# A change to a kernel

A Trainium2 kernel in Tile for eight cores. Each change is traced through the code before it is run; then its result is given, and at the end why.

## The inputs

From the reference program:

~~~python
D_MODEL = 1024
BATCH = 1
SEQ = 1024
DEPTH = 1
N_ATT_HEADS = 8
ATT_HEAD_DIM = 64
ATT_WIDTH = N_ATT_HEADS * ATT_HEAD_DIM
KV_LATENT = 128
IDX_HEADS = 4
IDX_DIM = 64
TOPK_MAX = 256
Q_BLOCK = 128
N_MLP_GROUPS = 8
MLP_GROUP_DIM = 64
MLP_WIDTH = N_MLP_GROUPS * MLP_GROUP_DIM
CHUNK = 128
MIX_WIDTH = ATT_WIDTH + MLP_WIDTH
D_FF = 2816
DEEPNORM_ALPHA = float((2 * DEPTH) ** 0.25)
DEEPNORM_BETA = float((8 * DEPTH) ** -0.25)
LN_EPS = 1e-5
IN_COLS = ATT_WIDTH + KV_LATENT + IDX_HEADS * IDX_DIM + IDX_DIM + IDX_HEADS + 2 * MLP_WIDTH
SPLITS = tuple(np.cumsum([ATT_WIDTH, KV_LATENT, IDX_HEADS * IDX_DIM, IDX_DIM, IDX_HEADS]).tolist())
kernel_name = "hybrid_dsa_gmlp_macaron_deepnorm"
_first_inputs = setup_float32
_narrow_inputs = setup_float32
~~~

The reference program's inputs, by name, type and shape, before any split over the cores:

~~~text
x: bfloat16 [1, 1024, 1024]
ffn1_w1: bfloat16 [1, 1024, 2816]
ffn1_w3: bfloat16 [1, 1024, 2816]
ffn1_w2: bfloat16 [1, 2816, 1024]
ln1_g: bfloat16 [1, 1024]
ln1_b: bfloat16 [1, 1024]
w_in: bfloat16 [1, 1024, 1988]
kv_norm_g: bfloat16 [1, 128]
w_uk: bfloat16 [1, 8, 128, 64]
w_uv: bfloat16 [1, 8, 128, 64]
gmlp_ln_g: bfloat16 [1, 512]
gmlp_ln_b: bfloat16 [1, 512]
gmlp_ws: bfloat16 [1, 8, 128, 128]
gmlp_bs: bfloat16 [1, 8, 128]
w_out: bfloat16 [1, 1024, 1024]
ln2_g: bfloat16 [1, 1024]
ln2_b: bfloat16 [1, 1024]
ffn2_w1: bfloat16 [1, 1024, 2816]
ffn2_w3: bfloat16 [1, 1024, 2816]
ffn2_w2: bfloat16 [1, 2816, 1024]
ln3_g: bfloat16 [1, 1024]
ln3_b: bfloat16 [1, 1024]
~~~

## The kernel

This version passes the check below.

~~~python
import numpy as np
from concourse import mybir
import concourse.bass as bass
from concourse.libnrt import PhysicalAddress, get_dma_mask_from_physical, logical_to_physical_core_id
F32 = mybir.dt.float32
F16 = mybir.dt.float16
BF = mybir.dt.bfloat16
A = mybir.AluOpType
AF = mybir.ActivationFunctionType
POOL = mybir.EngineType.Pool
GROUP = [list(range(8))]
ALPHA = 2.0 ** 0.25
EPS = 1e-5
NIT = 12
BIG = 16384.0
TIE = 2.0 ** -12
S1 = 16.0
S2 = 64.0
SM = 16.0 * ALPHA
def input_shard_spec():
    return {
        "x": (None, ("core_a", "core_b"), None),
        "ffn1_w1": (None, None, "hbm"),
        "ffn1_w3": (None, None, "hbm"),
        "ffn1_w2": (None, "hbm", None),
    }
def kernel(tc, ins, outs):
    nc = tc.nc
    V, S, G, PE, SP = nc.vector, nc.scalar, nc.gpsimd, nc.tensor, nc.sync
    x = ins["x"][0]
    from contextlib import ExitStack
    with ExitStack() as es:
        C = es.enter_context(tc.sbuf_pool(name="const", bufs=1))
        W = es.enter_context(tc.sbuf_pool(name="wts", bufs=11))
        B = es.enter_context(tc.sbuf_pool(name="work", bufs=1))
        R2 = es.enter_context(tc.sbuf_pool(name="rot", bufs=2))
        P1 = es.enter_context(tc.psum_pool(name="one", bufs=4))
        P2 = es.enter_context(tc.psum_pool(name="two", bufs=2))
        def one(dt=F32, shape=(128, 512)):
            return P1.tile(list(shape), dt, name="one", tag="one")
        def two():
            return P2.tile([128, 1024], F32, name="two", tag="two")
        def chunk():
            return W.tile([128, 4096], BF, name="wchunk", tag="wchunk")
        def after(inst, dep):
            tc.add_manual_dep(inst.ins, dep.ins.name, mybir.DependencyInfo(mybir.DependencyClass.Sync, mybir.DependencyReason.DATA),
                              reason="keep the exchange's DMA window clear")
        rbuf = [C.tile([128, 512], F32, name="rbuf%d" % i) for i in range(2)]
        ki_all = C.tile([128, 8, 128], F16, name="ki_all")
        c_all = C.tile([128, 8, 256], F16, name="c_all")
        OUT = ((0, 384), (384, 384), (768, 256))
        yP = [C.tile([128, 8, n], BF, name="yP%d" % a) for a, n in OUT]
        cc = es.enter_context(tc.collective(
            replica_groups=GROUP,
            shared_outs=[rbuf[0][:], rbuf[1][:], ki_all[:], c_all[:]] + [y[:] for y in yP], sems=7))
        es.enter_context(tc.manual_schedule())
        zb = C.tile([128, 512], BF, name="zb")
        V.memset(zb[:], 0.0)
        xin = B.tile([128, 2048], BF, name="xin", tag="u")
        for i in range(2):
            SP.dma_start(out=xin[:, i * 1024:(i + 1) * 1024], in_=x[i * 128:(i + 1) * 128, :])
        w1v = ins["ffn1_w1"][0].rearrange("(k p) f -> p k f", p=128)
        w3v = ins["ffn1_w3"][0].rearrange("(k p) f -> p k f", p=128)
        w2v = ins["ffn1_w2"][0].rearrange("(t p) d -> p t d", p=128)
        NF1 = 11
        w1c, w3c, w2c = [], [], []
        for c0 in range(0, NF1, 4):
            n = min(4, NF1 - c0)
            t1, t3 = chunk(), chunk()
            v1 = t1[:].rearrange("p (k f) -> p k f", k=8)
            v3 = t3[:].rearrange("p (k f) -> p k f", k=8)
            step = 2 if c0 == 0 else n
            for s in range(0, n, step):
                m = min(step, n - s)
                a, b = (c0 + s) * 128, (c0 + s + m) * 128
                ks = 4 if (c0, s) == (0, 0) else 8
                for v, wv in ((v1, w1v), (v3, w3v)):
                    for k0 in range(0, 8, ks):
                        SP.dma_start(out=v[:, k0:k0 + ks, s * 128:(s + m) * 128], in_=wv[:, k0:k0 + ks, a:b])
            w1c.append(v1)
            w3c.append(v3)
        lnb = {}
        for nm in ("ln1_b", "ln2_b"):
            lnb[nm] = C.tile([8, 128], BF, name="rows_" + nm)
            SP.dma_start(out=lnb[nm][:], in_=ins[nm][0].rearrange("(k p) -> k p", p=128))
        wuk_n = C.tile([128, 8, 64], BF, name="wuk_n")
        SP.dma_start(out=wuk_n[:], in_=ins["w_uk"][0].rearrange("h c d -> c h d"))
        ws_n = C.tile([128, 8, 128], BF, name="ws_n")
        SP.dma_start(out=ws_n[:], in_=ins["gmlp_ws"][0].rearrange("g t s -> t g s"))
        for c0 in range(0, NF1, 4):
            n = min(4, NF1 - c0)
            t = chunk()
            v = t[:].rearrange("p (t d) -> p t d", t=4)
            SP.dma_start(out=v[:, 0:n, :], in_=w2v[:, c0:c0 + n, :])
            w2c.append(v)
        def bc_tile(nm, n):
            t = C.tile([128, n], BF, name="bc_" + nm, tag="bc_" + nm.replace("ln3", "ln1"))
            i = SP.dma_start(out=t[:], in_=ins[nm].broadcast_to([128, n]))
            return t, i
        win = ins["w_in"][0].rearrange("(k p) f -> p k f", p=128)
        def load_win(a, b):
            t = chunk()
            v = t[:].rearrange("p (k f) -> p k f", k=8)
            return v, SP.dma_start(out=v[:, :, 0:b - a], in_=win[:, :, a:b])
        wI, _ = load_win(512, 964)
        kvg, _ = bc_tile("kv_norm_g", 128)
        ones_h = C.tile([128, 128], F16, name="ones_h")
        idh = C.tile([128, 128], F16, name="idh")
        idb = C.tile([128, 128], BF, name="idb")
        G.memset(ones_h[:], 1.0)
        G.affine_select(out=idh[:], in_=ones_h[:], pattern=[[-1, 128]], base=0, channel_multiplier=1,
                        compare_op=A.is_equal, fill=0.0)
        V.tensor_copy(idb[:], idh[:])
        gpid = G.partition_id()
        tab = nc.inline_tensor(np.arange(1024, dtype=np.float32).reshape(1024, 1), name="qpos_table")
        qpos = C.tile([128, 1], F32, name="qpos")
        G.dma_start(out=qpos[:], in_=tab[bass.ds(gpid * 128, 128), :])
        jj = B.tile([128, 1024], F32, name="jj", tag="t4a")
        G.iota(jj[:], pattern=[[1, 1024]], base=0, channel_multiplier=0, allow_small_or_imprecise_dtypes=True)
        bsel = C.tile([8, 512], BF, name="bsel")
        G.memset(bsel[:], 1.0)
        G.affine_select(out=bsel[:], in_=bsel[:], pattern=[[1, 512]], base=0, channel_multiplier=-64,
                        compare_op=A.is_ge, fill=0.0)
        G.affine_select(out=bsel[:], in_=bsel[:], pattern=[[-1, 512]], base=63, channel_multiplier=64,
                        compare_op=A.is_ge, fill=0.0)
        rsel = C.tile([8, 1024], BF, name="rsel")
        G.memset(rsel[:], 1.0)
        G.affine_select(out=rsel[:], in_=rsel[:], pattern=[[1, 1024]], base=0, channel_multiplier=-128,
                        compare_op=A.is_ge, fill=0.0)
        G.affine_select(out=rsel[:], in_=rsel[:], pattern=[[-1, 1024]], base=127, channel_multiplier=128,
                        compare_op=A.is_ge, fill=0.0)
        idr = C.tile([128, 128], F16, name="idr")
        V.tensor_scalar(out=idr[:], in0=idh[:], scalar1=ALPHA / SM, scalar2=None, op0=A.mult)
        mhalf = C.tile([128, 1], F32, name="mhalf")
        V.memset(mhalf[:], -0.5)
        dum = C.tile([128, 1], F32, name="dum")
        def warm(n, rhs=None):
            d = one()
            for _ in range(n):
                PE.matmul(d[:], lhsT=idb[:], rhs=zb[:] if rhs is None else rhs, start=True, stop=True)
        first = [two()[:, 0:512] for _ in range(2)]
        for i in range(4):
            for t in first:
                PE.matmul(t, lhsT=zb[:, 0:128], rhs=zb[:], start=(i == 0), stop=False)
        S.activation(out=dum[:], in_=mhalf[:], func=AF.Silu)
        xT = yP[0][:].rearrange("p a b -> p (a b)")[:, 0:2048].rearrange("p (a b) -> p a b", a=8)
        for i in range(2):
            for hf in range(2):
                pt = one(BF, (128, 1024))
                for j in range(4):
                    k = hf * 4 + j
                    PE.transpose(pt[:, j * 128:(j + 1) * 128], xin[:, i * 1024 + k * 128:i * 1024 + (k + 1) * 128], idb[:])
                src = pt[:, 0:512].rearrange("p (k t) -> p k t", k=4)
                dst = xT[:, hf * 4:hf * 4 + 4, i * 128:(i + 1) * 128]
                if hf == 0:
                    S.activation(out=dst, in_=src, func=AF.Copy)
                else:
                    V.tensor_copy(dst, src)
        cm = C.tile([128, 1024], F16, name="cm")
        def mask_tables():
            cmx = B.tile([128, 1024], F32, name="cmx", tag="t4b")
            V.tensor_scalar(out=cmx[:], in0=jj[:], scalar1=qpos[:], scalar2=-40000.0, op0=A.is_gt, op1=A.mult)
            V.scalar_tensor_tensor(out=cm[:], in0=jj[:], scalar=-TIE, in1=cmx[:], op0=A.mult, op1=A.add)
        ta = B.tile([128, NIT, 3], F32, name="ta")
        tb = B.tile([128, NIT + 1, 3], F32, name="tb")
        tw = B.tile([128, NIT, 2], F32, name="tw")
        z3 = B.tile([128, 3], F32, name="z3")
        zm = B.tile([128, 3], F32, name="zm")
        zw = B.tile([128, 3], F32, name="zw")
        V.memset(ta[:], 1e9)
        V.memset(z3[:], 1e9)
        LO, HI, ZW = -BIG - 64.0, BIG + 64.0, 1024 * TIE
        for j, v in enumerate((-ZW / 2 - LO / 2, HI / 2 + ZW / 2, LO / 2)):
            V.memset(zm[:, j:j + 1], v)
        for j, v in enumerate((ZW + LO, HI - ZW, -LO)):
            V.memset(zw[:, j:j + 1], v)
        for i in range(NIT):
            V.memset(tw[:, i, 0:1], 2.0 ** -(i + 1))
            V.memset(tw[:, i, 1:2], -2.0 ** -(i + 1) if i == NIT - 1 else -2.0 ** -(i + 2))
        vpar = V.partition_id() % 2
        hT = yP[1][:].bitcast(F16).rearrange("p a b -> p (a b)")[:, 0:NF1 * 256].rearrange("p (a b) -> p a b", a=NF1)
        for f0 in range(0, NF1, 2):
            n = min(2, NF1 - f0)
            pa, pb = first if f0 == 0 else (one(), one())
            for wc, ps in ((w1c, pa), (w3c, pb)):
                if f0 == 0:
                    for kh in range(2):
                        for i in range(2):
                            for j in range(2):
                                for k in range(4 * kh, 4 * kh + 4):
                                    PE.matmul(ps[:, j * 256 + i * 128:j * 256 + (i + 1) * 128],
                                              lhsT=wc[0][:, k, j * 128:(j + 1) * 128],
                                              rhs=xT[:, k, i * 128:(i + 1) * 128], start=False,
                                              stop=(kh, i, j, k) == (1, 1, 1, 7))
                    continue
                for j in range(n):
                    f = f0 + j
                    for k in range(8):
                        PE.matmul(ps[:, j * 256:(j + 1) * 256],
                                  lhsT=wc[f // 4][:, k, (f % 4) * 128:(f % 4 + 1) * 128],
                                  rhs=xT[:, k, :], start=(k == 0), stop=(k == 7))
            sl = R2.tile([128, 512], F32, name="silu", tag="p")
            w = n * 256
            S.activation(out=sl[:, :w], in_=pa[:, :w], func=AF.Silu)
            pv3, sv3 = (t[:, :w].rearrange("p (f t) -> p f t", f=n) for t in (pb, sl))
            for i in range(2):
                slot = (vpar if i == 0 else 1 - vpar) * 128
                V.scalar_tensor_tensor(out=hT[:, f0:f0 + n, bass.ds(slot, 128)], in0=pv3[:, :, i * 128:(i + 1) * 128],
                                       scalar=1.0 / S1, in1=sv3[:, :, i * 128:(i + 1) * 128], op0=A.mult, op1=A.mult)
            if f0 == 6:
                mask_tables()
        wukT = C.tile([128, 4, 128], BF, name="wukT")
        pt = one(BF, (128, 1024))
        for j in range(4):
            PE.transpose(pt[:, j * 128:(j + 1) * 128], wuk_n[:, 2 * j:2 * j + 2, :].rearrange("p a d -> p (a d)"), idb[:])
        V.tensor_copy(wukT[:].rearrange("p a b -> p (a b)"), pt[:, 0:512])
        G.affine_select(out=ws_n[:], in_=ws_n[:], pattern=[[0, 8], [-1, 128]], base=0, channel_multiplier=1,
                        compare_op=A.is_ge, fill=0.0)
        wsT = C.tile([128, 8, 128], BF, name="wsT")
        pt = one(BF, (128, 1024))
        for j in range(8):
            PE.transpose(pt[:, j * 128:(j + 1) * 128], ws_n[:, j, :], idb[:])
        V.tensor_copy(wsT[:].rearrange("p a b -> p (a b)"), pt[:])
        PIECES = ((0, 512), (512, 320), (832, 192))
        def ffn_half(y, piece, hv, wcs, nf):
            a, n = piece
            for f in range(nf):
                PE.matmul(y[:, 0:n], lhsT=hv(f),
                          rhs=wcs[f // 4][:, f % 4, a:a + n],
                          start=(f == 0), stop=(f == nf - 1))
        wki2 = C.tile([128, 8, 128], BF, name="wki2")
        for i in range(2):
            V.tensor_copy(wki2[:, :, i * 64:(i + 1) * 64], wI[:, :, 384:448])
        ysend = [B.tile([128, 512], F32, name="ysend%d" % i, tag=("t4a", "sc")[i]) for i in range(2)]
        xr = B.tile([128, 1024], F32, name="xr", tag="t4b")
        for n in range(2):
            yo = one()
            ffn_half(yo, (n * 512, 512), lambda f: hT[:, f, 128:256], w2c, NF1)
            gate0 = S.activation(out=ysend[n][:], in_=yo[:], func=AF.Copy, scale=S1 / (2 * ALPHA))
            if n == 0:
                g1, d = bc_tile("ln1_g", 1024)
                after(d, gate0)
                b1, _ = bc_tile("ln1_b", 1024)
            for arm in tc.SwitchCoreId([POOL], n=128):
                pe = PhysicalAddress.from_phys(arm.pa.phys ^ 1)
                cc.remote_dma(rbuf[n][:], ysend[n][:], remote_sem=cc.sems[5 + n], pid=pe.pnc, routing_id=pe.rid,
                              dma_engine_mask=get_dma_mask_from_physical(arm.pa.phys, pe.phys))
            cc.wait_inc(cc.sems[5 + n], 16, acquire=[rbuf[n][:]])
            V.tensor_tensor(out=xr[:, n * 512:(n + 1) * 512], in0=xin[:, bass.ds(vpar * 1024 + n * 512, 512)],
                                    in1=rbuf[n][:], op=A.add)
        wQ, d = load_win(0, 512)
        after(d, gate0)
        wZ1, _ = load_win(1476, 1988)
        bs_n = C.tile([8, 128], BF, name="bs_n")
        SP.dma_start(out=bs_n[:], in_=ins["gmlp_bs"][0])
        def residual_stats(ps, scale, res, name, pieces):
            u = B.tile([128, 1024], F32, name="u", tag="u")
            st = B.tile([128, len(ps), 6], F32, name="st_" + name)
            for i, (a, n) in enumerate(pieces):
                sl = slice(a, a + n)
                V.scalar_tensor_tensor(out=u[:, sl], in0=ps[i][:, 0:n], scalar=scale, in1=res[:, sl], op0=A.mult, op1=A.add)
                V.bn_stats(out=st[:, i, :], in_=u[:, sl])
            return u, st
        def moments(st, eps, name):
            mv = B.tile([128, 2], F32, name="mv_" + name)
            V.bn_aggr(out=mv[:], in_=st[:].rearrange("p a b -> p (a b)"))
            ve = B.tile([128, 1], F32, name="ve_" + name)
            V.tensor_scalar(out=ve[:], in0=mv[:, 1:2], scalar1=eps, scalar2=None, op0=A.add)
            rs = B.tile([128, 1], F32, name="rs_" + name)
            G.tensor_tensor(out=rs[:], in0=ve[:], in1=mhalf[:], op=A.pow)
            return mv, rs
        def shifts(rows):
            pts = []
            for q in range(4):
                pt = one()
                PE.matmul(pt[:, 0:256], lhsT=rows[:], rhs=rsel[:, q * 256:(q + 1) * 256], start=True, stop=False)
                pts.append(pt)
            return pts
        def norm_T(halves, mv, rs, g, pts):
            vs, res = [], []
            for i in range(2):
                v = B.tile([128, 512], F16, name="xn%d" % i, tag="xn%d" % i)
                V.scalar_tensor_tensor(out=v[:], in0=halves[i], scalar=mv[:, 0:1], in1=g[:, i * 512:(i + 1) * 512],
                                       op0=A.subtract, op1=A.mult)
                vs.append(v)
            dgr = B.tile([128, 128], F16, name="dgr", tag="dgr")
            S.activation(out=dgr[:], in_=idh[:], func=AF.Copy, scale=rs[:])
            for q in range(4):
                xt = B.tile([128, 2, 128], F16, name="xnT%d" % q, tag="xnT%d" % q)
                for j in range(2):
                    a = (q % 2) * 256 + j * 128
                    PE.matmul(pts[q][:, j * 128:(j + 1) * 128], lhsT=vs[q // 2][:, a:a + 128], rhs=dgr[:],
                              start=False, stop=(j == 1))
                dst = xt[:].rearrange("p a b -> p (a b)")
                if q % 2 == 0:
                    S.activation(out=dst, in_=pts[q][:, 0:256], func=AF.Copy)
                else:
                    V.tensor_copy(dst, pts[q][:, 0:256])
                res.append(xt)
            return vs, lambda k: res[k // 2][:, k % 2, :]
        yw = [one() for _ in PIECES]
        for n, pc in enumerate(PIECES):
            ffn_half(yw[n], pc, lambda f: hT[:, f, 0:128], w2c, NF1)
        warm(4)
        pts = shifts(lnb["ln1_b"])
        u1, st1 = residual_stats(yw, S1 / (2 * ALPHA), xr, "l1", PIECES)
        mv1, rs1 = moments(st1, EPS / ALPHA ** 2, "l1")
        xn1, x1T = norm_T([u1[:, 0:512], u1[:, 512:1024]], mv1, rs1, g1, pts)
        pk = one()
        for k in range(8):
            PE.matmul(pk[:, 0:128], lhsT=wki2[:, k, :], rhs=x1T(k), start=(k == 0), stop=(k == 7))
        kib = B.tile([128, 128], F16, name="kib")
        S.activation(out=kib[:], in_=pk[:, 0:128], func=AF.Copy)
        inc = cc.remote_dma_broadcast_einops(ki_all[:], kib[:], remote_sem=cc.sems[0], repeat="R p f -> S p R f")
        cc.wait_inc(cc.sems[0], inc, acquire=[ki_all[:]])
        pc = one()
        for k in range(8):
            PE.matmul(pc[:, 0:128], lhsT=x1T(k), rhs=wI[:, k, 0:128], start=(k == 0), stop=(k == 7))
        for k in range(8):
            PE.matmul(pc[:, 128:132], lhsT=x1T(k), rhs=wI[:, k, 448:452], start=(k == 0), stop=(k == 7))
        sq = B.tile([128, 128], F32, name="sq")
        ssq = B.tile([128, 1], F32, name="ssq")
        S.activation(out=sq[:], in_=pc[:, 0:128], func=AF.Square, accum_out=ssq[:])
        msq = B.tile([128, 1], F32, name="msq")
        V.tensor_scalar(out=msq[:], in0=ssq[:], scalar1=1.0 / 128, scalar2=EPS, op0=A.mult, op1=A.add)
        crs = B.tile([128, 1], F32, name="crs")
        G.tensor_tensor(out=crs[:], in0=msq[:], in1=mhalf[:], op=A.pow)
        wis = B.tile([128, 4], F32, name="wis")
        V.tensor_scalar(out=wis[:], in0=pc[:, 128:132], scalar1=0.5 / 8.0, scalar2=None, op0=A.mult)
        dg = B.tile([128, 4, 128], F16, name="dg")
        cb = B.tile([128, 256], F16, name="cb")
        V.scalar_tensor_tensor(out=cb[:, 0:128], in0=pc[:, 0:128], scalar=crs[:], in1=kvg[:], op0=A.mult, op1=A.mult)
        pq = one()
        for j in range(2):
            for k in range(8):
                PE.matmul(pq[:, j * 128:(j + 1) * 128], lhsT=wI[:, k, 128 + j * 128:256 + j * 128], rhs=x1T(k),
                          start=(k == 0), stop=(k == 7))
        acc2 = [two(), two()]
        acc = [t[:, 0:512] for t in acc2]
        def fill(n):
            for _ in range(n):
                PE.matmul(acc2[0][:, 512:1024], lhsT=idb[:], rhs=zb[:], start=True, stop=True)
        pqq = acc2[1][:, 512:1024]
        def q_part(js):
            for j in js:
                for k in range(8):
                    PE.matmul(pqq[:, j * 128:(j + 1) * 128], lhsT=wQ[:, k, j * 128:(j + 1) * 128], rhs=x1T(k),
                              start=(k == 0), stop=(k == 7))
        q_part((0,))
        pt = one(F16, (128, 1024))
        PE.transpose(pt[:, 0:128], cb[:, 0:128], idh[:])
        V.tensor_copy(cb[:, 128:256], pt[:, 0:128])
        inc = cc.remote_dma_broadcast_einops(c_all[:], cb[:], remote_sem=cc.sems[1], repeat="R p f -> S p R f")
        cc.wait_inc(cc.sems[1], inc, acquire=[c_all[:]])
        for h in range(4):
            gate3 = V.tensor_scalar(out=dg[:, h, :], in0=idh[:], scalar1=wis[:, h:h + 1], scalar2=None, op0=A.mult)
        wZ0, d = load_win(964, 1476)
        after(d, gate3)
        qiT = B.tile([128, 2, 128], F16, name="qiT")
        S.activation(out=qiT[:].rearrange("p a b -> p (a b)"), in_=pq[:, 0:256], func=AF.Copy)
        S.activation(out=dum[:], in_=mhalf[:], func=AF.Gelu_apprx_tanh)
        qT = B.tile([128, 4, 128], F16, name="qT")
        rl = [R2.tile([128, 1024], F16, name="rl%d" % h, tag=("p", "ms")[h % 2]) for h in range(4)]
        def logits(h, n, lg=None):
            lo = 64 * (h % 2)
            lg = one()[:] if lg is None else lg
            PE.matmul(lg, lhsT=qiT[lo:lo + 64, h // 2, :], rhs=ki_all[lo:lo + 64, 4 * n:4 * n + 4, :],
                      start=True, stop=True)
            if n == 0:
                S.activation(out=rl[h][:, 0:512], in_=lg, func=AF.Relu)
            else:
                V.tensor_scalar(out=rl[h][:, 512:1024], in0=lg, scalar1=0.0, scalar2=None, op0=A.max)
        def weigh(h, ns=(1, 0)):
            for n in ns:
                i = PE.matmul(acc[n], lhsT=dg[:, h, :], rhs=rl[h][:, n * 512:(n + 1) * 512],
                              start=(h == 0), stop=(h == 3))
            return i
        fill(3)
        for h, n in ((0, 0), (0, 1), (1, 0), (1, 1)):
            logits(h, n)
        logits(2, 0, acc2[0][:, 512:1024])
        logits(2, 1)
        weigh(0, (1,))
        for n in (1, 0):
            logits(3, n)
        weigh(0, (0,))
        for h in range(1, 4):
            gate2 = weigh(h)
        glg, d = bc_tile("gmlp_ln_g", 512)
        after(d, gate2)
        glb, _ = bc_tile("gmlp_ln_b", 512)
        wuv = C.tile([128, 8, 64], BF, name="wuv")
        SP.dma_start(out=wuv[:], in_=ins["w_uv"][0].rearrange("h c d -> c h d"))
        wo_v = ins["w_out"][0].rearrange("(t p) d -> p t d", p=128)
        woc = []
        for i in range(2):
            t = chunk()
            v = t[:].rearrange("p (t d) -> p t d", t=4)
            SP.dma_start(out=v[:], in_=wo_v[:, 4 * i:4 * i + 4, :])
            woc.append(v)
        g2, _ = bc_tile("ln2_g", 1024)
        b2, _ = bc_tile("ln2_b", 1024)
        NF2 = 22
        w1v = ins["ffn2_w1"][0].rearrange("(k p) f -> p k f", p=128)
        w3v = ins["ffn2_w3"][0].rearrange("(k p) f -> p k f", p=128)
        w2v = ins["ffn2_w2"][0].rearrange("(t p) d -> p t d", p=128)
        f1c, f3c, f2c = [], [], []
        for c0 in range(0, NF2, 4):
            n = min(4, NF2 - c0)
            for wv, lst in ((w1v, f1c), (w3v, f3c)):
                t = chunk()
                v = t[:].rearrange("p (k f) -> p k f", k=8)
                SP.dma_start(out=v[:, :, 0:n * 128], in_=wv[:, :, c0 * 128:(c0 + n) * 128])
                lst.append(v)
        for c0 in range(0, NF2, 4):
            n = min(4, NF2 - c0)
            t = chunk()
            v = t[:].rearrange("p (t d) -> p t d", t=4)
            SP.dma_start(out=v[:, 0:n, :], in_=w2v[:, c0:c0 + n, :])
            f2c.append(v)
        g3, _ = bc_tile("ln3_g", 1024)
        b3, _ = bc_tile("ln3_b", 1024)
        ax1 = B.tile([128, 1024], F32, name="ax1", tag="t4b")
        ax16 = B.tile([128, 1024], F16, name="ax16", tag="u")
        def residual2():
            for i in range(2):
                sl = slice(i * 512, (i + 1) * 512)
                S.activation(out=ax1[:, sl], in_=xn1[i][:], func=AF.Copy, scale=rs1[:])
                G.tensor_tensor(out=ax1[:, sl], in0=ax1[:, sl], in1=b1[:, sl], op=A.add)
        am2 = B.tile([128, 2], F32, name="am2")
        for n in (1, 0):
            V.tensor_reduce(out=am2[:, n:n + 1], in_=acc[n], op=A.max, axis=mybir.AxisListType.X,
                            apply_absolute_value=True)
        amax = B.tile([128, 1], F32, name="amax")
        V.tensor_scalar(out=amax[:], in0=am2[:, 0:1], scalar1=am2[:, 1:2], scalar2=1.0 / BIG, op0=A.max, op1=A.mult)
        V.tensor_scalar(out=amax[:], in0=amax[:], scalar1=1e-30, scalar2=None, op0=A.max)
        ainv = B.tile([128, 1], F32, name="ainv")
        V.reciprocal(out=ainv[:], in_=amax[:])
        sn = B.tile([128, 1024], F16, name="sn")
        sn1 = B.tile([128, 512], F16, name="sn1", tag="vl")
        V.scalar_tensor_tensor(out=sn[:, 0:512], in0=acc[0], scalar=ainv[:], in1=cm[:, 0:512], op0=A.mult, op1=A.add)
        S.activation(out=sn1[:], in_=acc[1], func=AF.Copy, scale=ainv[:])
        V.tensor_tensor(out=sn[:, 512:1024], in0=sn1[:], in1=cm[:, 512:1024], op=A.add)
        ug = B.tile([128, 512], F16, name="ug")
        vg = B.tile([128, 512], F32, name="vg", tag="vg")
        vn = B.tile([128, 512], F32, name="vn", tag="vn")
        vl = B.tile([128, 512], F16, name="vl", tag="vl")
        gsum = B.tile([128, 1], F32, name="gsum")
        gssq = B.tile([128, 1], F32, name="gssq")
        gnm = B.tile([128, 1], F32, name="gnm")
        gve = B.tile([128, 1], F32, name="gve")
        grs = B.tile([128, 1], F32, name="grs")
        def gate_part(dst, wz):
            pz = one()
            for k in range(8):
                PE.matmul(pz[:], lhsT=x1T(k), rhs=wz[:, k, :], start=(k == 0), stop=(k == 7))
            if dst is vg:
                S.activation(out=vg[:], in_=pz[:], func=AF.Gelu_apprx_tanh, accum_out=gsum[:])
                G.tensor_scalar(out=gnm[:], in0=gsum[:], scalar1=-1.0 / 512, scalar2=None, op0=A.mult)
                S.activation(out=vn[:], in_=vg[:], func=AF.Square, bias=gnm[:], accum_out=gssq[:])
                G.tensor_scalar(out=gve[:], in0=gssq[:], scalar1=1.0 / 512, scalar2=EPS, op0=A.mult, op1=A.add)
                G.tensor_tensor(out=grs[:], in0=gve[:], in1=mhalf[:], op=A.pow)
                G.tensor_tensor(out=gnm[:], in0=gnm[:], in1=grs[:], op=A.mult)
            else:
                S.activation(out=ug[:], in_=pz[:], func=AF.Gelu_apprx_tanh)
        gate_part(vg, wZ1)
        q_part((1, 2, 3))
        S.activation(out=qT[:].rearrange("p a b -> p (a b)"), in_=pqq, func=AF.Copy)
        pab = two()
        for h in range(8):
            lo = 64 * (h % 2)
            a = lo * 8 + (h // 2) * 128
            PE.matmul(pab[:, a:a + 128], lhsT=wukT[lo:lo + 64, h // 2, :], rhs=qT[lo:lo + 64, h // 2, :],
                      start=True, stop=True)
        S.activation(out=vn[:], in_=vg[:], func=AF.Identity, scale=grs[:], bias=gnm[:])
        G.tensor_tensor(out=vn[:], in0=vn[:], in1=glg[:], op=A.mult)
        G.tensor_tensor(out=vl[:], in0=vn[:], in1=glb[:], op=A.add)
        gate_part(ug, wZ0)
        qab = B.tile([128, 8, 128], F16, name="qab")
        S.activation(out=qab[:].rearrange("p (i r) b -> p r i b", r=2), in_=pab[:].rearrange("p (r i b) -> p r i b", r=2, i=4),
                     func=AF.Copy, scale=0.125)
        S.activation(out=dum[:], in_=mhalf[:], func=AF.Exp)
        scrs = [B.tile([128, 1024], F16, name="scr%d" % i, tag=t) for i, t in ((0, "sc"), (1, "t4a"))]
        scr = scrs[0]
        scr3 = B.tile([128, 3], F32, name="scr3")
        V.tensor_scalar(out=scr[:], in0=sn[:], scalar1=-ZW + TIE / 2, scalar2=0.0, op0=A.is_ge, op1=A.add, accum_out=z3[:, 0:1])
        V.tensor_scalar(out=scrs[1][:], in0=sn[:], scalar1=TIE / 2, scalar2=0.0, op0=A.is_ge, op1=A.add, accum_out=z3[:, 1:2])
        wid = B.tile([128, 1], F32, name="wid")
        scr3b = B.tile([128, 3], F32, name="scr3b")
        V.scalar_tensor_tensor(out=scr3[:], in0=z3[:], scalar=255.5, in1=zm[:], op0=A.is_ge, op1=A.mult,
                               accum_out=tb[:, 0, 1:2])
        V.scalar_tensor_tensor(out=scr3b[:], in0=z3[:], scalar=255.5, in1=zw[:], op0=A.is_ge, op1=A.mult, accum_out=wid[:])
        def probe(i):
            scr = scrs[i % 2]
            V.tensor_scalar(out=scr[:], in0=sn[:], scalar1=tb[:, i, 1:2], scalar2=0.0, op0=A.is_ge, op1=A.add,
                            accum_out=ta[:, i, 0:1])
            if i == 0:
                V.tensor_scalar(out=tb[:, 0:NIT, 0:3:2], in0=tw[:], scalar1=wid[:], scalar2=None, op0=A.mult)
            return V.scalar_tensor_tensor(out=scr3[:], in0=ta[:, i, :], scalar=255.5, in1=tb[:, i, :], op0=A.is_ge, op1=A.mult,
                                          accum_out=tb[:, i + 1, 1:2])
        def paced(dep, n):
            d = one()
            for j in range(n):
                i = PE.matmul(d[:], lhsT=idb[:], rhs=zb[:], start=True, stop=True)
                if j == 0:
                    after(i, dep)
        mb = B.tile([128, 1024], BF, name="mb")
        gmT = B.tile([128, 4, 128], F16, name="gmT")
        def gm_trans():
            pt = one(F16, (128, 1024))
            for j in range(4):
                PE.transpose(pt[:, j * 128:(j + 1) * 128], gm[:, j * 128:(j + 1) * 128], idh[:])
            S.activation(out=gmT[:].rearrange("p a b -> p (a b)"), in_=pt[:, 0:512], func=AF.Copy)
        rsum = B.tile([128, 8], F32, name="rsum")
        rinv = B.tile([128, 8], F32, name="rinv")
        nmx = B.tile([128, 8], F32, name="nmx")
        ss, mss, ps, pTs, pos = ({} for _ in range(5))
        def scores(h):
            s = two()
            for n in range(2):
                PE.matmul(s[:, n * 512:(n + 1) * 512], lhsT=qab[:, h, :], rhs=c_all[:, 4 * n:4 * n + 4, 128:256],
                          start=True, stop=True)
            ss[h] = s
        def maxes(h):
            rowmax(h)
            expo(h)
        def rowmax(h):
            ms = R2.tile([128, 1024], F32, name="ms", tag="ms")
            V.tensor_tensor_reduce(out=ms[:], in0=ss[h][:], in1=mb[:], op0=A.add, op1=A.min, scale=-1.0, scalar=3e38,
                                   accum_out=nmx[:, h:h + 1])
            mss[h] = ms
        def expo(h):
            p = R2.tile([128, 1024], F16, name="p", tag="p")
            S.activation(out=p[:], in_=mss[h][:], func=AF.Exp, scale=-1.0, bias=nmx[:, h:h + 1], accum_out=rsum[:, h:h + 1])
            ps[h] = p
        def part(k):
            return (0, k) if k < 3 else (1, k - 3)
        def trans(h):
            if h == 6:
                pts = [P2.tile([128, 2048], F16, name="two", tag="two") for _ in range(2)]
            else:
                pts = [one(F16, (128, 1024)), one(F16, (128, 1024))]
            for k in range(8):
                t, j = part(k)
                PE.transpose(pts[t][:, j * 128:(j + 1) * 128], ps[h][:, k * 128:(k + 1) * 128], idh[:])
            b = R2.tile([128, 640], F16, name="pTb", tag="pTb")
            a = R2.tile([128, 384], F16, name="pTa", tag="pTa")
            pTs[h] = (a, b, pts)
            trans_out(h)
        def trans_out(h):
            a, b, pts = pTs[h]
            if h == 6:
                V.tensor_copy(a[:], pts[0][:, 0:384])
            else:
                S.activation(out=a[:], in_=pts[0][:, 0:384], func=AF.Copy)
            V.tensor_copy(b[:], pts[1][:, 0:640])
        def values(h):
            if h in (0, 4, 7):
                pos[h] = (one(), h)
            else:
                pos[h] = pos[h - 1]
            po, h0 = pos[h]
            for k in range(8):
                t, j = part(k)
                PE.matmul(po[:, (h - h0) * 128:(h - h0 + 1) * 128], lhsT=c_all[:, k, 0:128],
                          rhs=pTs[h][t][:, j * 128:(j + 1) * 128], start=(k == 0), stop=(k == 7))
        oT = B.tile([128, 8, 128], F16, name="oT")
        att = B.tile([128, 512], F16, name="att")
        attT = {}
        def latent(h0, h1):
            po = pos[h0][0]
            dst, src = oT[:, h0:h1, :].rearrange("p a b -> p (a b)"), po[:, 0:(h1 - h0) * 128]
            if h0 == 4:
                V.tensor_scalar(out=dst, in0=src, scalar1=1.0 / 64, scalar2=None, op0=A.mult)
            else:
                S.activation(out=dst, in_=src, func=AF.Copy, scale=1.0 / 64)
        def uv(pa, h0, h1):
            for h in range(h0, h1):
                PE.matmul(pa[:, (h % 4) * 64:(h % 4 + 1) * 64], lhsT=oT[:, h, :], rhs=wuv[:, h, :], start=True, stop=True)
        def norm(pa, h0, h1):
            n = h1 - h0
            c0 = h0 % 4 * 64
            V.tensor_tensor(out=att[:, h0 * 64:h1 * 64].rearrange("p (h d) -> p h d", h=n),
                            in0=pa[:, c0:c0 + n * 64].rearrange("p (h d) -> p h d", h=n),
                            in1=rinv[:, h0:h1].unsqueeze(2).broadcast_to([128, n, 64]), op=A.mult)
        def recip(h0, h1):
            hs = slice(h0, h1)
            V.tensor_scalar(out=rinv[:, hs], in0=rsum[:, hs], scalar1=SM / 64, scalar2=None, op0=A.mult)
            V.reciprocal(out=rinv[:, hs], in_=rinv[:, hs])
        def turn(j0, j1, on_dve=False):
            pt = one(F16, (128, 1024))
            t = B.tile([128, (j1 - j0) * 128], F16, name="attT%d" % j0)
            for j in range(j0, j1):
                PE.transpose(pt[:, (j - j0) * 128:(j - j0 + 1) * 128], att[:, j * 128:(j + 1) * 128], idh[:])
                attT[j] = t[:, (j - j0) * 128:(j - j0 + 1) * 128]
            if on_dve:
                V.tensor_copy(t[:], pt[:, 0:(j1 - j0) * 128])
            else:
                S.activation(out=t[:], in_=pt[:, 0:(j1 - j0) * 128], func=AF.Copy)
        for i in range(NIT):
            dep = probe(i)
            if i < NIT - 1:
                paced(dep, 2)
            if i == 2:
                pv = one()
                PE.matmul(pv[:], lhsT=bs_n[:], rhs=bsel[:], start=True, stop=False)
                for g in range(8):
                    PE.matmul(pv[:, g * 64:(g + 1) * 64], lhsT=wsT[:, g, :], rhs=vl[:, g * 64:(g + 1) * 64], start=False, stop=(g == 7))
                svs = B.tile([128, 512], F32, name="svs", tag="vg")
                S.activation(out=svs[:], in_=pv[:], func=AF.Copy, scale=1.0 / SM)
                gm = B.tile([128, 512], F16, name="gm", tag="vl")
                G.tensor_tensor(out=gm[:], in0=svs[:], in1=ug[:], op=A.mult)
                residual2()
            if i == 4:
                scores(0)
                scores(1)
            if i == 5:
                gm_trans()
            if i == 7:
                for n in range(2):
                    sl = slice(n * 512, (n + 1) * 512)
                    y = one()
                    for j in range(4):
                        PE.matmul(y[:], lhsT=gmT[:, j, :], rhs=woc[1][:, j, sl], start=(j == 0), stop=(j == 3))
                    gr = B.tile([128, 512], F32, name="gr%d" % n, tag=("vn", "vg")[n])
                    S.activation(out=gr[:], in_=y[:], func=AF.Copy, scale=SM / ALPHA)
                    G.tensor_tensor(out=ax16[:, sl], in0=ax1[:, sl], in1=gr[:], op=A.add)
        V.tensor_scalar(out=mb[:], in0=sn[:], scalar1=tb[:, NIT, 1:2], scalar2=-1e30, op0=A.is_lt, op1=A.mult)
        maxes(0)
        maxes(1)
        HALVES = ((0, 512), (512, 512))
        def out_proj(j):
            for i, (a, n) in enumerate(HALVES):
                PE.matmul(ym[i], lhsT=attT[j], rhs=woc[0][:, j, a:a + n], start=False, stop=False)
        for h in range(7):
            if h + 2 < 8:
                scores(h + 2)
                rowmax(h + 2)
            trans(h)
            if h + 2 < 8:
                expo(h + 2)
            if h > 0:
                values(h - 1)
        latent(0, 4)
        values(6)
        ym = [two()[:, 0:512] for _ in HALVES]
        recip(0, 8)
        latent(4, 7)
        trans(7)
        pa = one()
        uv(pa, 0, 4)
        norm(pa, 0, 4)
        pa = one()
        uv(pa, 4, 7)
        norm(pa, 4, 7)
        PE.matmul(ym[0], lhsT=idr[:], rhs=ax16[:, 0:512], start=True, stop=False)
        values(7)
        latent(7, 8)
        turn(0, 2, on_dve=True)
        pb = one()
        uv(pb, 7, 8)
        norm(pb, 7, 8)
        PE.matmul(ym[1], lhsT=idr[:], rhs=ax16[:, 512:1024], start=True, stop=False)
        out_proj(0)
        turn(2, 4)
        out_proj(1)
        S.activation(out=dum[:], in_=mhalf[:], func=AF.Silu)
        for i, (a, n) in enumerate(HALVES):
            for j in (2, 3):
                PE.matmul(ym[i], lhsT=attT[j], rhs=woc[0][:, j, a:a + n], start=False, stop=(j == 3))
        warm(5)
        pts = shifts(lnb["ln2_b"])
        st2 = B.tile([128, 2, 6], F32, name="st_l2")
        for i in range(2):
            V.bn_stats(out=st2[:, i, :], in_=ym[i])
        mv2, rs2 = moments(st2, EPS / SM ** 2, "l2")
        xn2, x2T = norm_T(ym, mv2, rs2, g2, pts)
        ax2 = B.tile([128, 1024], F32, name="ax2", tag="t4a")
        for i in range(2):
            sl = slice(i * 512, (i + 1) * 512)
            S.activation(out=ax2[:, sl], in_=xn2[i][:], func=AF.Copy, scale=rs2[:])
            G.tensor_tensor(out=ax2[:, sl], in0=ax2[:, sl], in1=b2[:, sl], op=A.add)
        h2 = B.tile([128, NF2, 128], F16, name="h2", tag="hT")
        for f0 in range(0, NF2, 4):
            n = min(4, NF2 - f0)
            pa, pb = one(), one()
            for wc, pp in ((f1c, pa), (f3c, pb)):
                for j in range(n):
                    f = f0 + j
                    for k in range(8):
                        PE.matmul(pp[:, j * 128:(j + 1) * 128], lhsT=wc[f // 4][:, k, (f % 4) * 128:(f % 4 + 1) * 128],
                                  rhs=x2T(k), start=(k == 0), stop=(k == 7))
            sl = R2.tile([128, 512], F32, name="silu", tag="p")
            w = n * 128
            S.activation(out=sl[:, :w], in_=pa[:, :w], func=AF.Silu)
            V.scalar_tensor_tensor(out=h2[:, f0:f0 + n, :].rearrange("p f t -> p (f t)"), in0=pb[:, :w],
                                   scalar=1.0 / S2, in1=sl[:, :w], op0=A.mult, op1=A.mult)
        pid = nc.partition_id()
        PIECES = ((0, 512), (512, 384), (896, 128))
        y2 = [one() for _ in PIECES]
        for n, pc in enumerate(PIECES):
            ffn_half(y2[n], pc, lambda f: h2[:, f, :], f2c, NF2)
        u3, st3 = residual_stats(y2, S2 / (2 * ALPHA), ax2, "l3", PIECES)
        mv3, rs3 = moments(st3, EPS / ALPHA ** 2, "l3")
        vo = [B.tile([128, n], F16, name="vo%d" % i, tag=("xn0", "xn1", "vl")[i]) for i, (a, n) in enumerate(OUT)]
        yo16 = [B.tile([128, n], BF, name="yo16_%d" % i) for i, (a, n) in enumerate(OUT)]
        def centered(i):
            a, n = OUT[i]
            V.scalar_tensor_tensor(out=vo[i][:], in0=u3[:, a:a + n], scalar=mv3[:, 0:1], in1=g3[:, a:a + n],
                                   op0=A.subtract, op1=A.mult)
        def scaled(i):
            S.activation(out=vs3[i][:], in_=vo[i][:], func=AF.Copy, scale=rs3[:])
        vs3 = [B.tile([128, n], F16, name="vs3_%d" % i, tag=("vn", "mb", "qab")[i]) for i, (a, n) in enumerate(OUT)]
        for i in range(2):
            centered(i)
        for i in range(3):
            if i < 2:
                scaled(i)
        for i, ((a, n), dst) in enumerate(zip(OUT, yP)):
            if i == 1:
                centered(2)
                scaled(2)
            V.tensor_tensor(out=yo16[i][:], in0=vs3[i][:], in1=b3[:, a:a + n], op=A.add)
            for arm in tc.SwitchCoreId([POOL], n=256):
                base, me = arm.logical - arm.logical % 8, arm.logical % 8
                dp = logical_to_physical_core_id(base, arm.node_id_4)
                pe = PhysicalAddress.from_phys(dp)
                if me != 0:
                    cc.remote_dma(dst[:, me, :], yo16[i][:], remote_sem=cc.sems[2 + i], pid=pe.pnc, routing_id=pe.rid,
                                  dma_engine_mask=get_dma_mask_from_physical(arm.pa.phys, dp))
                else:
                    tot = sum(bin(get_dma_mask_from_physical(logical_to_physical_core_id(base + s, arm.node_id_4), dp)).count("1")
                              for s in range(1, 8))
                    cc.wait_inc(cc.sems[2 + i], tot, acquire=[dst[:]])
        ov = outs[0][0].rearrange("(r p) d -> p r d", p=128)
        with tc.If(pid == 0):
            for (a, n), y in zip(OUT, yo16):
                SP.dma_start(out=ov[:, 0, a:a + n], in_=y[:])
            for (a, n), dst in zip(OUT, yP):
                SP.dma_start(out=ov[:, 1:8, a:a + n], in_=dst[:, 1:8, :])
~~~

## The check

Each version is built for the chip and then run in the instruction-level simulator with its race detector on. The run must end, and the outputs must be finite and agree with the reference within bounds. A version can fail by a data race, a semaphore race, a deadlock, NaN or inf, wrong values, a read of memory that it has not written, or a refusal by the build. The simulator fills memory that was never written with NaN and refuses most reads of bytes that still belong to an earlier tile. Tile gives a tile its slot at its first write; tiles of one tag take their slots in the order in which the code first writes them, while other ready work may be reordered; a deadlock over slots is found when the kernel is built. The race detector takes semaphore waits and drains, with what follows from them, as order. Queue order serves between TensorE's matmuls and transposes, except in the row-tile case below; on another engine it does not order a compute instruction's write after an earlier compute instruction's read, whatever the distance. It also counts as data races, when nothing orders them, two engines on one PSUM bank and 32-partition quadrant, reads included; two matmuls from different row tiles of one tiling mode into one bank and quadrant; and two Pool instructions in which different Q7 cores both read or both write the same 16 partitions, the cores being counted from each operand's start partition. A wait on an engine's compute instruction covers its earlier compute instructions. Most reads of SBUF or PSUM bytes last written under another tensor's name are refused, padding included.

## Change 1, to the kernel above

~~~diff
--- before.py
+++ after.py
@@ -47,7 +47,7 @@
                               reason="keep the exchange's DMA window clear")
         rbuf = [C.tile([128, 512], F32, name="rbuf%d" % i) for i in range(2)]
         ki_all = C.tile([128, 8, 128], F16, name="ki_all")
-        c_all = C.tile([128, 8, 256], F16, name="c_all")
+        c_all = C.tile([128, 8, 128], F16, name="c_all")
         OUT = ((0, 384), (384, 384), (768, 256))
         yP = [C.tile([128, 8, n], BF, name="yP%d" % a) for a, n in OUT]
         cc = es.enter_context(tc.collective(
@@ -328,8 +328,8 @@
         wis = B.tile([128, 4], F32, name="wis")
         V.tensor_scalar(out=wis[:], in0=pc[:, 128:132], scalar1=0.5 / 8.0, scalar2=None, op0=A.mult)
         dg = B.tile([128, 4, 128], F16, name="dg")
-        cb = B.tile([128, 256], F16, name="cb")
-        V.scalar_tensor_tensor(out=cb[:, 0:128], in0=pc[:, 0:128], scalar=crs[:], in1=kvg[:], op0=A.mult, op1=A.mult)
+        cb = B.tile([128, 2, 128], F16, name="cb")
+        V.scalar_tensor_tensor(out=cb[:, 0, :], in0=pc[:, 0:128], scalar=crs[:], in1=kvg[:], op0=A.mult, op1=A.mult)
         pq = one()
         for j in range(2):
             for k in range(8):
@@ -348,9 +348,9 @@
                               start=(k == 0), stop=(k == 7))
         q_part((0,))
         pt = one(F16, (128, 1024))
-        PE.transpose(pt[:, 0:128], cb[:, 0:128], idh[:])
-        V.tensor_copy(cb[:, 128:256], pt[:, 0:128])
-        inc = cc.remote_dma_broadcast_einops(c_all[:], cb[:], remote_sem=cc.sems[1], repeat="R p f -> S p R f")
+        PE.transpose(pt[:, 0:128], cb[:, 0, :], idh[:])
+        V.tensor_copy(cb[:, 1, :], pt[:, 0:128])
+        inc = cc.remote_dma_broadcast_einops(c_all[:], cb[:, 1, :], remote_sem=cc.sems[1], repeat="R p f -> S p R f")
         cc.wait_inc(cc.sems[1], inc, acquire=[c_all[:]])
         for h in range(4):
             gate3 = V.tensor_scalar(out=dg[:, h, :], in0=idh[:], scalar1=wis[:, h:h + 1], scalar2=None, op0=A.mult)
@@ -473,12 +473,21 @@
             PE.matmul(pab[:, a:a + 128], lhsT=wukT[lo:lo + 64, h // 2, :], rhs=qT[lo:lo + 64, h // 2, :],
                       start=True, stop=True)
         S.activation(out=vn[:], in_=vg[:], func=AF.Identity, scale=grs[:], bias=gnm[:])
+        qab = B.tile([128, 8, 128], F16, name="qab")
+        S.activation(out=qab[:].rearrange("p (i r) b -> p r i b", r=2), in_=pab[:].rearrange("p (r i b) -> p r i b", r=2, i=4),
+                     func=AF.Copy, scale=0.125)
+        vbuf = [rbuf[0][:].bitcast(F16), rbuf[1][:].bitcast(F16), ki_all[:].rearrange("p a b -> p (a b)"),
+                B.tile([128, 1024], F16, name="vals")[:]]
+        vals = [vbuf[k // 2][:, (k % 2) * 512:(k % 2 + 1) * 512] for k in range(8)]
+        def head_values(ks):
+            for k in ks:
+                pv = one()
+                PE.matmul(pv[:], lhsT=c_all[:, k, :], rhs=wuv[:].rearrange("p a b -> p (a b)"), start=True, stop=True)
+                S.activation(out=vals[k], in_=pv[:], func=AF.Copy)
+        head_values((0, 1))
         G.tensor_tensor(out=vn[:], in0=vn[:], in1=glg[:], op=A.mult)
         G.tensor_tensor(out=vl[:], in0=vn[:], in1=glb[:], op=A.add)
         gate_part(ug, wZ0)
-        qab = B.tile([128, 8, 128], F16, name="qab")
-        S.activation(out=qab[:].rearrange("p (i r) b -> p r i b", r=2), in_=pab[:].rearrange("p (r i b) -> p r i b", r=2, i=4),
-                     func=AF.Copy, scale=0.125)
         S.activation(out=dum[:], in_=mhalf[:], func=AF.Exp)
         scrs = [B.tile([128, 1024], F16, name="scr%d" % i, tag=t) for i, t in ((0, "sc"), (1, "t4a"))]
         scr = scrs[0]
@@ -511,14 +520,14 @@
             for j in range(4):
                 PE.transpose(pt[:, j * 128:(j + 1) * 128], gm[:, j * 128:(j + 1) * 128], idh[:])
             S.activation(out=gmT[:].rearrange("p a b -> p (a b)"), in_=pt[:, 0:512], func=AF.Copy)
-        rsum = B.tile([128, 8], F32, name="rsum")
-        rinv = B.tile([128, 8], F32, name="rinv")
+        rsum = [B.tile([128, 4], F32, name="rsum%d" % i) for i in range(2)]
+        rinv = [B.tile([128, 4], F32, name="rinv%d" % i) for i in range(2)]
         nmx = B.tile([128, 8], F32, name="nmx")
         ss, mss, ps, pTs, pos = ({} for _ in range(5))
         def scores(h):
             s = two()
             for n in range(2):
-                PE.matmul(s[:, n * 512:(n + 1) * 512], lhsT=qab[:, h, :], rhs=c_all[:, 4 * n:4 * n + 4, 128:256],
+                PE.matmul(s[:, n * 512:(n + 1) * 512], lhsT=qab[:, h, :], rhs=c_all[:, 4 * n:4 * n + 4, :],
                           start=True, stop=True)
             ss[h] = s
         def maxes(h):
@@ -531,62 +540,37 @@
             mss[h] = ms
         def expo(h):
             p = R2.tile([128, 1024], F16, name="p", tag="p")
-            S.activation(out=p[:], in_=mss[h][:], func=AF.Exp, scale=-1.0, bias=nmx[:, h:h + 1], accum_out=rsum[:, h:h + 1])
+            S.activation(out=p[:], in_=mss[h][:], func=AF.Exp, scale=-1.0, bias=nmx[:, h:h + 1], accum_out=rsum[h // 4][:, h % 4:h % 4 + 1])
             ps[h] = p
-        def part(k):
-            return (0, k) if k < 3 else (1, k - 3)
         def trans(h):
-            if h == 6:
-                pts = [P2.tile([128, 2048], F16, name="two", tag="two") for _ in range(2)]
-            else:
-                pts = [one(F16, (128, 1024)), one(F16, (128, 1024))]
+            pt = one(F16, (128, 1024))
             for k in range(8):
-                t, j = part(k)
-                PE.transpose(pts[t][:, j * 128:(j + 1) * 128], ps[h][:, k * 128:(k + 1) * 128], idh[:])
+                PE.transpose(pt[:, k * 128:(k + 1) * 128], ps[h][:, k * 128:(k + 1) * 128], idh[:])
             b = R2.tile([128, 640], F16, name="pTb", tag="pTb")
             a = R2.tile([128, 384], F16, name="pTa", tag="pTa")
-            pTs[h] = (a, b, pts)
-            trans_out(h)
-        def trans_out(h):
-            a, b, pts = pTs[h]
+            pTs[h] = (a, b)
             if h == 6:
-                V.tensor_copy(a[:], pts[0][:, 0:384])
+                V.tensor_copy(a[:], pt[:, 0:384])
             else:
-                S.activation(out=a[:], in_=pts[0][:, 0:384], func=AF.Copy)
-            V.tensor_copy(b[:], pts[1][:, 0:640])
+                S.activation(out=a[:], in_=pt[:, 0:384], func=AF.Copy)
+            V.tensor_copy(b[:], pt[:, 384:1024])
         def values(h):
-            if h in (0, 4, 7):
-                pos[h] = (one(), h)
-            else:
-                pos[h] = pos[h - 1]
-            po, h0 = pos[h]
+            if h % 4 == 0:
+                pos[h // 4] = one()
+            po = pos[h // 4]
             for k in range(8):
-                t, j = part(k)
-                PE.matmul(po[:, (h - h0) * 128:(h - h0 + 1) * 128], lhsT=c_all[:, k, 0:128],
-                          rhs=pTs[h][t][:, j * 128:(j + 1) * 128], start=(k == 0), stop=(k == 7))
-        oT = B.tile([128, 8, 128], F16, name="oT")
+                a, b = pTs[h]
+                lhsT = a[:, k * 128:(k + 1) * 128] if k < 3 else b[:, (k - 3) * 128:(k - 2) * 128]
+                PE.matmul(po[:, (h % 4) * 64:(h % 4 + 1) * 64], lhsT=lhsT, rhs=vals[k][:, h * 64:(h + 1) * 64],
+                          start=(k == 0), stop=(k == 7))
         att = B.tile([128, 512], F16, name="att")
         attT = {}
-        def latent(h0, h1):
-            po = pos[h0][0]
-            dst, src = oT[:, h0:h1, :].rearrange("p a b -> p (a b)"), po[:, 0:(h1 - h0) * 128]
-            if h0 == 4:
-                V.tensor_scalar(out=dst, in0=src, scalar1=1.0 / 64, scalar2=None, op0=A.mult)
-            else:
-                S.activation(out=dst, in_=src, func=AF.Copy, scale=1.0 / 64)
-        def uv(pa, h0, h1):
-            for h in range(h0, h1):
-                PE.matmul(pa[:, (h % 4) * 64:(h % 4 + 1) * 64], lhsT=oT[:, h, :], rhs=wuv[:, h, :], start=True, stop=True)
-        def norm(pa, h0, h1):
-            n = h1 - h0
-            c0 = h0 % 4 * 64
-            V.tensor_tensor(out=att[:, h0 * 64:h1 * 64].rearrange("p (h d) -> p h d", h=n),
-                            in0=pa[:, c0:c0 + n * 64].rearrange("p (h d) -> p h d", h=n),
-                            in1=rinv[:, h0:h1].unsqueeze(2).broadcast_to([128, n, 64]), op=A.mult)
-        def recip(h0, h1):
-            hs = slice(h0, h1)
-            V.tensor_scalar(out=rinv[:, hs], in0=rsum[:, hs], scalar1=SM / 64, scalar2=None, op0=A.mult)
-            V.reciprocal(out=rinv[:, hs], in_=rinv[:, hs])
+        def norm(i):
+            V.tensor_scalar(out=rinv[i][:], in0=rsum[i][:], scalar1=SM, scalar2=None, op0=A.mult)
+            V.reciprocal(out=rinv[i][:], in_=rinv[i][:])
+            V.tensor_tensor(out=att[:, i * 256:(i + 1) * 256].rearrange("p (h d) -> p h d", h=4),
+                            in0=pos[i][:, 0:256].rearrange("p (h d) -> p h d", h=4),
+                            in1=rinv[i][:].unsqueeze(2).broadcast_to([128, 4, 64]), op=A.mult)
         def turn(j0, j1, on_dve=False):
             pt = one(F16, (128, 1024))
             t = B.tile([128, (j1 - j0) * 128], F16, name="attT%d" % j0)
@@ -616,6 +600,8 @@
                 scores(1)
             if i == 5:
                 gm_trans()
+            if i == 6:
+                head_values((2, 3, 4))
             if i == 7:
                 for n in range(2):
                     sl = slice(n * 512, (n + 1) * 512)
@@ -625,6 +611,7 @@
                     gr = B.tile([128, 512], F32, name="gr%d" % n, tag=("vn", "vg")[n])
                     S.activation(out=gr[:], in_=y[:], func=AF.Copy, scale=SM / ALPHA)
                     G.tensor_tensor(out=ax16[:, sl], in0=ax1[:, sl], in1=gr[:], op=A.add)
+        head_values((5, 6, 7))
         V.tensor_scalar(out=mb[:], in0=sn[:], scalar1=tb[:, NIT, 1:2], scalar2=-1e30, op0=A.is_lt, op1=A.mult)
         maxes(0)
         maxes(1)
@@ -639,30 +626,20 @@
             trans(h)
             if h + 2 < 8:
                 expo(h + 2)
+            if h == 6:
+                ym = [two()[:, 0:512] for _ in HALVES]
+                for i, (a, n) in enumerate(HALVES):
+                    PE.matmul(ym[i], lhsT=idr[:], rhs=ax16[:, a:a + n], start=True, stop=False)
             if h > 0:
                 values(h - 1)
-        latent(0, 4)
         values(6)
-        ym = [two()[:, 0:512] for _ in HALVES]
-        recip(0, 8)
-        latent(4, 7)
+        norm(0)
         trans(7)
-        pa = one()
-        uv(pa, 0, 4)
-        norm(pa, 0, 4)
-        pa = one()
-        uv(pa, 4, 7)
-        norm(pa, 4, 7)
-        PE.matmul(ym[0], lhsT=idr[:], rhs=ax16[:, 0:512], start=True, stop=False)
+        turn(0, 2)
         values(7)
-        latent(7, 8)
-        turn(0, 2, on_dve=True)
-        pb = one()
-        uv(pb, 7, 8)
-        norm(pb, 7, 8)
-        PE.matmul(ym[1], lhsT=idr[:], rhs=ax16[:, 512:1024], start=True, stop=False)
+        norm(1)
         out_proj(0)
-        turn(2, 4)
+        turn(2, 4, on_dve=True)
         out_proj(1)
         S.activation(out=dum[:], in_=mhalf[:], func=AF.Silu)
         for i, (a, n) in enumerate(HALVES):
~~~

### Trace

1. The hunks, in order.
 - `c_all` shrinks from [128,8,256] to [128,8,128] F16 and stays in `shared_outs`.
 - `cb` becomes [128,2,128]. The normalised latent goes to `cb[:, 0, :]`.
 - The transpose goes to `cb[:, 1, :]`, and only that half is broadcast on `cc.sems[1]`.
 - `qab` moves ahead of the gate work. `vbuf`/`vals` lay eight [128,512] F16 blocks over `rbuf[0]`, `rbuf[1]`, `ki_all` and a new tile `vals`. `head_values` fills them, and blocks 0 and 1 are called there.
 - `rsum` and `rinv` become two [128,4] tiles each. `scores` reads `c_all[:, 4n:4n+4, :]`.
 - `trans` uses one `one` tile instead of two, and the P2 pair at h == 6 goes. `values` puts queries on partitions. `oT`, `latent`, `uv` and `recip` go, and `norm(i)` is new.
 - `head_values((2,3,4))` runs at i == 6, and `(5,6,7)` after the probes.
 - `ym` is opened inside the loop at h == 6, and the tail is reordered.

2. Broadcast. The source `cb[:, 1, :]` is [128,128], the form of `kib[:]` under the same pattern `"R p f -> S p R f"`, and the destination is [128,8,128] like `ki_all`. Each partition sends 256 contiguous bytes. `V.tensor_copy(cb[:, 1, :], pt[:, 0:128])` writes them first. The wait uses the returned `inc`, so no constant goes stale. `cc.wait_inc(cc.sems[1], inc, acquire=[c_all[:]])` still covers the whole tile.

3. What `c_all` now means. `cb[:, 0, :]` is [token, latent], so the transpose is [latent, token]. `scores` contracts latent: lhsT `qab[:, h, :]` with a moving operand of 4×128 = 512 columns, as the former columns 128:256 did. No remaining line reads an untransposed `c_all`: the old `values` was its only reader.

4. `head_values` arithmetic. lhsT `c_all[:, k, :]` is [latent, 128 keys] and rhs `wuv` is [latent, 512], so the output is [128 keys, 512] fp32, exactly one 2 KiB bank. F16 against BF was already used for `oT` and `wuv`. ScalarE copies it to F16. Block k holds head h at `h * 64`, which is what `vals[k][:, h * 64:(h + 1) * 64]` reads.

5. Block addresses. k=0: `rbuf[0]` columns 0:512. k=3: `rbuf[1]` columns 512:1024. k=5: `ki_all` columns 512:1024. k=7: the upper half of `vals`. `rbuf` is 512 fp32 = 2048 bytes = 1024 F16, so the slices fit provided `bitcast` scales the last dimension; the passing code bitcasts only between equal sizes, so the widening form is shown by no other line. All eight blocks are written by calls (0,1), (2,3,4), (5,6,7) before the first `values`.

6. Can a remote write land on `rbuf` or `ki_all` after they are reused? Each `rbuf[n]` gets one message from the paired core, and `cc.wait_inc(cc.sems[5 + n], 16, acquire=[rbuf[n][:]])` precedes its only reader, the addition into `xr`. `ki_all` gets its blocks once, and the wait on `cc.sems[0]` takes the full `inc` before the logits. The local ScalarE writes follow these acquires, and Tile tracks the write-after-read on the VectorE addition and on the logits matmuls. The bytes are then read under the same tensors' names. Local writing into a shared tile also occurs with `xT` in `yP[0]`. This closes.

7. Does earlier use of `c_all` and `wuv` on TensorE make a cycle? `head_values((0, 1))` follows `pab`. The SP queue ahead of `wuv` holds `glg`, gated on `gate2`, and `glb`; `gate2` is a matmul issued earlier. The chunk loads that wait for slots come after `wuv`. Every core issues its `c` broadcast before that point. No cycle.

8. Slots of `one` (four). Each `head_values` tile is freed by its ScalarE copy. In the head loop, `pos[0]` opens at h=1 and `pos[1]` at h=5. Both stay open until `norm(0)`, leaving two slots for `trans`, which needs one per trip. At the tail, `trans(7)` and `turn(0, 2)` run after `norm(0)` is written, and `turn(2, 4)` after `norm(1)`. Every release is issued before the need.

9. Slots of `two`. `pab` is released by `qab`, then `scores(0)` and `scores(1)` take both. `scores(7)` and `rowmax(7)` happen at h=5. At h=6 no score is made, so both `ym` tiles get slots whose readers are already issued. Each `ym` starts with the `idr` matmul, `start=True`, in a bank of its own. `out_proj` adds with `start=False`, and the j=3 matmul has `stop=True`. `ax16` was finished in the i == 7 trip.

10. `trans` now has ScalarE reading `pt[:, 0:384]` and VectorE reading `pt[:, 384:1024]` in one bank. The Trainium skill's PSUM page says that two engines on one bank and quadrant collide, reads included, even at disjoint columns. Are these two reads ordered? No data ties them: `a` and `b` are separate tiles. The automatic dependency tracking, however, works by bank: any same-bank pair of two engines within a tensor is serialised, not only overlapping bytes. `pt` is one tensor, so the second copy gets a wait on the first. `tc.manual_schedule()` fixes the order of issue; no printed line shows it removing those waits. For h=6 both copies are on VectorE. The cost is overlap, not correctness, provided that tracking holds here.

11. `values`. lhsT is [keys, queries] from `a` for k<3 and from `b` for k=3..7; k=7 gives `b[:, 512:640]`, the end of the tile. rhs is [keys, 64]. The output is [queries, 64] at `(h % 4) * 64`, so four heads use 256 columns. Does `start=True` of h=1 damage h=0? The PSUM page says that it clears bits, not data, and the group of h=0 has already had its k=7 matmul. No two groups are open together in one bank.

12. `pTa`/`pTb` rotation by two: `trans(h)` writes while `values(h-1)` is still to come, so two are live. `trans(7)` comes after `values(5)` and `values(6)`, so its slot is freed by issued work.

13. Scale. Before: (po/64)·64/(SM·rsum). Now: po/(SM·rsum), po being fp32 in PSUM. The 1/64 protected the F16 `oT`, which is gone. `vals` holds unweighted values whose softmax averages, divided by SM, already had to fit F16 in `att`, so overflow is not indicated.

14. `norm`. `norm(0)` uses `rsum[0]` (heads 0..3, `values(3)` at h=4) and `norm(1)` uses `rsum[1]` after `values(7)`. One PSUM input, one SBUF input: legal. `att` halves 0:256 and 256:512 match `turn(0, 2)` and `turn(2, 4)`.

15. Other checks. Space: −2048 (`c_all`), −2048 (`oT`), +2048 (`vals`), plus small tiles; it shrinks. `qab` keeps its own tag, later reused by `vs3_2`. No call to a removed function remains.

16. Weighing. No certain fault emerged. The riskiest new access is the pair of copies from one `pt` bank on ScalarE and VectorE, closed by the per-bank serialisation within a tensor (step 10). Next come the widening `bitcast` of step 5 and the reuse of exchange buffers, the latter closed by the acquires in step 6. The forecast is that the version passes.

Verdict before the run: it passes the check (chance of passing: 82 in 100).

### Result

The version passed the check.

## Why change 1 passed

A near version failed with a data race:

~~~text
concourse.bass_interp.WorkerRaceCondition: Worker process crashed during simulation: 1 (exit code 1)
Worker 1 raised bass_rust.RaceCondition: Multi-core race on yP0_116: prior op issued by core 0, current op issued by core 6 (detected on core 0)
WRITE(yP0_116) without proper synchronization with prior op READ(yP0_116) which is core 0 PE instruction #1024, but this WRITE is only synchronized with core 0 PE instructions through #728.
[cut]
~~~

From that version to this one:

~~~diff
--- before.py
+++ after.py
@@ -477,6 +477,7 @@
         S.activation(out=qab[:].rearrange("p (i r) b -> p r i b", r=2), in_=pab[:].rearrange("p (r i b) -> p r i b", r=2, i=4),
                      func=AF.Copy, scale=0.125)
-        vbuf = [t[:].bitcast(F16).rearrange("p a b -> p (a b)") for t in yP[0:2]]
-        vals = [vbuf[k // 6][:, (k % 6) * 512:(k % 6 + 1) * 512] for k in range(8)]
+        vbuf = [rbuf[0][:].bitcast(F16), rbuf[1][:].bitcast(F16), ki_all[:].rearrange("p a b -> p (a b)"),
+                B.tile([128, 1024], F16, name="vals")[:]]
+        vals = [vbuf[k // 2][:, (k % 2) * 512:(k % 2 + 1) * 512] for k in range(8)]
         def head_values(ks):
             for k in ks:
~~~

The easiest place to break is where the eight value blocks live. They stay in use until `values(7)`, and shared tiles can be written by other cores. The near version put them in `yP[0:2]`. At the end each core with `me != 0` sends `cc.remote_dma(dst[:, me, :], yo16[i][:], ...)` into core 0's `yP`. The sender waits for nothing that core 0's TensorE does late. The message shows this: core 6 writes `yP0_116` while it is ordered only after core 0's PE instructions through #728, and so not after the read by #1024. That read is a `values` matmul taking a block: the only other TensorE reads of that tile are the far earlier ones of `xT`.

The passing lines use `rbuf[0]`, `rbuf[1]`, `ki_all` and a private `vals`. Each `rbuf[n]` takes one message and `ki_all` one broadcast from each of the eight cores. All have arrived before the blocks are written: `cc.wait_inc` itself holds no engine, but its `acquire=` makes this core's later accesses to the buffer wait for the full count. The addition into `xr` and the logits matmuls come after that, and no later remote write targets these tiles. The rule comes from the message and the settled semantics of `wait_inc`: a push into a shared tile must be ordered before or after each of the receiver's local uses of those bytes.

On a chip. No chip run of this version is shown, and a pass in the simulator leaves that open.

The trace in hindsight. The forecast was right. Step 6 decided it: one round of deliveries per buffer, an acquire, then local reuse. Its aside "Local writing into a shared tile also occurs with `xT` in `yP[0]`" is true but proves nothing about late reads; the near version reused that very tile and raced. Step 15 says "Space: −2048 (`c_all`), −2048 (`oT`), +2048 (`vals`)": `c_all` loses 8×128×2 = 2048, `oT` was 2048 and `vals` is 2048, so these hold. Step 7 is wrong that the chunk loads that wait for slots come after `wuv`: with `bufs=11`, `wZ1` and `wZ0` are the twelfth and thirteenth chunks and are queued on SP ahead of `wuv`. They wait for `w1c[0]` and `w3c[0]`, whose FFN1 matmuls are issued earlier, so its conclusion of no cycle still holds. Step 13's range argument, that averages fit so the values must, is a guess; the run settles it for these inputs. The result also settles step 5's widening `bitcast` and step 10's shared bank in the simulator only.

To carry over. When a shared exchange tile is reused as local scratch, list every remote write into it over the whole kernel and check that each is ordered before the first local write or after the last local read of that reuse on the receiving core.
